# A change to a kernel

A Trainium2 kernel in Tile. Each change is traced through the code before it is run; then its result is given, and at the end why.

## The inputs

From the reference program:

~~~python
D_MODEL = 1024
BATCH = 1
SEQ = 512
DEPTH = 2
DEC_BATCH = 1
DEC_SEQ = 512
PAST_LEN = 128
RET_WIDTH = D_MODEL // 2
RET_HEADS = 4
RET_HEAD_DIM = RET_WIDTH // RET_HEADS
HY_WIDTH = D_MODEL // 4
POOL_WIDTH = D_MODEL // 4
POOL_GROUPS = 4
POOL_GROUP_DIM = POOL_WIDTH // POOL_GROUPS
POOL_WINDOWS = (2, 4, 8, 16)
IN_WIDTH = 4 * RET_WIDTH + 3 * HY_WIDTH + POOL_WIDTH
CHUNK = 128
ROPE_THETA = 10000.0
HY_ORDER = 2
HY_EMB_BANDS = 16
HY_EMB_DIM = 1 + 2 * HY_EMB_BANDS
HY_FILTER_HIDDEN = 64
HY_MIN_DECAY = math.log(1e-2) / 1.5
HY_MAX_DECAY = math.log(1e-2) / 0.3
D_FF = 2816
PLE_DIM = 256
EPS = 1e-6
kernel_name = "hybrid_retention_hyena_pool_encoder"
~~~

The reference program's inputs, by name, type and shape:

~~~text
x_prompt: float32 [1, 512, 1024]
x_sample: float32 [1, 512, 1024]
p_prompt: float32 [2, 1, 512, 256]
p_sample: float32 [2, 1, 512, 256]
norm_mix: float32 [2, 1024]
w_in: float32 [2, 1024, 3072]
ret_decay_fwd: float32 [2, 4]
ret_decay_bwd: float32 [2, 4]
ret_gn: float32 [2, 512]
hy_short_conv: float32 [2, 3, 768]
hy_w1: float32 [2, 33, 64]
hy_b1: float32 [2, 64]
hy_freq: float32 [2, 64]
hy_w2: float32 [2, 64, 64]
hy_b2: float32 [2, 64]
hy_w3: float32 [2, 64, 1024]
hy_bias: float32 [2, 2, 256]
pool_w: float32 [2, 4, 64, 64]
pool_scale: float32 [2, 256]
w_out: float32 [2, 1024, 1024]
norm_ffn: float32 [2, 1024]
ffn_w_up: float32 [2, 1024, 5632]
ffn_conv: float32 [2, 3, 2816]
ffn_w_down: float32 [2, 2816, 1024]
ple_w: float32 [2, 256, 1024]
ple_gate_w: float32 [2, 1024, 1024]
ple_norm: float32 [2, 1024]
norm_final: float32 [1024]
~~~

## The kernel

This version passes the check below. Parts that the changes do not touch are left out, as marked.

~~~python
from contextlib import ExitStack
import numpy as np
import concourse.bass as bass
import concourse.tile as tile
from concourse import mybir
from concourse._compat import with_exitstack
F32 = mybir.dt.float32
F16 = mybir.dt.float16
ACTF = mybir.ActivationFunctionType
ALU = mybir.AluOpType
PSUM = bass.MemoryType.PSUM
DRAM = bass.MemoryType.DRAM
T = 512
DM = 1024
NB = DM // 128
DEPTH = 2
HEADS = 4
DFF = 2816
NPAIR = DFF // 128
PARTS = [(0, 6), (6, 12), (12, 18), (18, 22)]
JOINT = 3
HYW = 256
EPS = 1e-6
WS = 64.0
QS = 8.0
PS = 8.0
VS = 4.0
MIXS = 16.0
FFS = 8.0
RS = 64.0
KS = 16384.0
LAG = 5
PLAIN = 3
LOOSE = {"fg": 2, "fu": 2, "o7": 1, "s7": 1, "q0": 1}
SOON = 100
GATED = 8
START = (5.0, 14.0, 3.0)
EARLY = "pl1"
FILTERS = (("r", 0), ("n", 0), ("i", 0), ("i", 1), ("r", 2), ("r", 3), ("i", 2), ("i", 3), ("r", 1))
LAT = {
    "cs": (0.9, 8.0),
    "h": (0.0, 8.0),
    "hb": (0.0, 13.0),
    "pool": (0.0, 15.0),
    "fold": (0.0, 7.0),
    "tok": (0.9, 4.0),
# ... lines 47 to 50 left out
    "ov": (2.6, 5.0),
    "mixr": (0.0, 7.5),
    "x": (0, 3.0),
    "act": (0, 2.5),
    "xs": (0.0, 1.5),
    "e": (0.0, 3.0),
    "xf": (0.0, 4.0),
    "xfb": (0.0, 9.0),
    "tot": (7.0, 8.0),
    "rec": (2.0, 0.0),
    "recip": (8.5, 4.0),
    "pace": (0.0, 2.0),
    "sin": (14.0, 17.0),
}
AHEAD = 21.0
WBUFS = 9
RBUFS = 4
V_NMIX, V_NFFN, V_PLE, V_GN, V_HYC, V_FC, V_PSC, V_LGF, V_LGB, V_END = 0, 8, 16, 24, 28, 46, 112, 114, 118, 122
def tile_order():
    names = ["v00", "v01", "v10", "v11"]
    for h, more in enumerate((["hy0", "hy1", "hy2", "hy3"], ["hy4", "hy5", "pl0"], ["pl1"], [])):
        names += [f"q{h}", f"k{h}", f"g{h}"] + more
    names += [f"o{m}" for m in range(NB)]
    for j in range(PLAIN):
        names += [f"fg{j}", f"fu{j}"]
    tiles, steps = list(names), list(names)
    for j in range(PLAIN, NPAIR):
        tiles += [f"fg{j}", f"fu{j}"]
        seven = [f"f{j}.{q}" for q in range(7)]
        if j == PLAIN:
            steps += seven
        else:
            last = steps.pop(cut)
            steps[cut:cut] = [seven[0], last, seven[1], seven[2]]
            steps += seven[3:]
        cut = len(steps) - 1
        for t, (a, b) in enumerate(PARTS):
            if j == b - 1 and t < JOINT:
                tiles += [f"e{x}{t}_{i}" for i in range(NB // 2) for x in "ab"]
                for i in range(NB // 2 + 1):
                    now, old = ([f"e{t}_{k}.{q}" for q in range(7)] for k in (i, i - 1))
                    if i == 0:
                        steps += now[:5]
                    elif i < NB // 2:
                        steps += [now[0], old[5], now[1], now[2], old[6], now[3], now[4]]
                    else:
                        steps += old[5:]
            elif j == b - 1:
                ds = [f"d{t}_{m}" for m in range(NB)]
                tiles += ds
                steps += ds
    more = ["p0", "p1"] + [f"s{m}" for m in range(NB)]
    return tiles + more, steps + more
def step_time(name):
    if name[0] == "e":
        a, b = PARTS[int(name[1])]
        return 0.3225 * (b - a)
    if "." in name:
        return 2.58
    if name[0] == "d":
        a, b = PARTS[int(name[1])]
        return 1.29 * (b - a)
    return 10.3
TILES, STEPS = tile_order()
TILE_AT = {n: i for i, n in enumerate(TILES)}
STEP_AT = {n: i for i, n in enumerate(STEPS)}
NT, NS = len(TILES), len(STEPS)
class Trunk:
    def __init__(self, ctx, tc, io, dbg=None, depth=DEPTH):
        self.tc, self.nc, self.io, self.dbg, self.depth = tc, tc.nc, io, dbg or {}, depth
        pool = lambda name, bufs, **k: ctx.enter_context(tc.tile_pool(name=name, bufs=bufs, **k))
        self.cp = pool("const", 1)
        self.wr = pool("wraw", RBUFS)
        self.wp = pool("wsplit", WBUFS)
        self.gp = pool("gen", 70)
        self.pp = pool("pad", 4)
        self.dp = pool("decay", 2)
        self.sp = pool("stat", 12)
        self.ps = pool("psum", 8, space=PSUM)
        self.dr = pool("dram", 1, space=DRAM)
        self.wt = {}
        self.plan_weights()
    def g(self, shape=(128, T), dt=F32, name="g"):
        return self.gp.tile(list(shape), dt, tag="g", name=name)
    def bank(self, shape=(128, T), dt=F32, name="ps"):
        return self.ps.tile(list(shape), dt, tag="ps", name=name)
    def act(self, out, in_, func=ACTF.Copy, **k):
        return self.nc.scalar.activation(out=out, in_=in_, func=func, **k)
    def stt(self, out, in0, scalar, in1, op0=ALU.mult, op1=ALU.add):
        return self.nc.vector.scalar_tensor_tensor(out=out, in0=in0, scalar=scalar, in1=in1, op0=op0, op1=op1)
    def tt(self, out, in0, in1, op, eng=None):
        return (eng or self.nc.vector).tensor_tensor(out=out, in0=in0, in1=in1, op=op)
    def ts(self, out, in0, s1, s2=None, op0=ALU.mult, op1=None, eng=None):
        k = {} if op1 is None else {"op1": op1}
        return (eng or self.nc.vector).tensor_scalar(out=out, in0=in0, scalar1=s1, scalar2=s2, op0=op0, **k)
    def load(self, out, in_):
        self.nc.sync.dma_start(out=out, in_=in_)
    def store(self, out, in_):
        self.nc.scalar.dma_start(out=out, in_=in_)
    def split(self, hi, lo, src, scale=1.0, eng=None):
        self.act(hi, src, scale=scale)
        if isinstance(scale, float) and scale == 1.0:
            self.tt(lo, src, hi, ALU.subtract, eng)
        else:
            self.stt(lo, src, scale, hi, ALU.mult, ALU.subtract)
    def dump(self, name, ap):
        if name in self.dbg:
            self.nc.sync.dma_start(out=self.dbg[name], in_=ap)
    def plan_weights(self):
        self.raws, self.pieces, self.need, self.at = [], [], [], []
        clock, wants = 0.0, []
        for i in range(self.depth * NS):
            l, name = divmod(i, NS)
            name = STEPS[name]
            j, _, q = name.partition(".")
            if not q:
# ... lines 167 to 169 left out
            else:
                if q == "0":
                    self.raws += [(l, r) for r in self.raw_names(j)]
                    self.pieces += [(self.piece_pair, l, j, k) for k in range(4)]
                wants.append((self.piece_pair, l, j, (0, 2, 2, 3, 3, 3, 3)[int(q)]))
            self.at.append(clock)
            clock += step_time(name)
        where = {p[1:]: k for k, p in enumerate(self.pieces)}
        for w in wants:
            self.need.append(max(self.need[-1:] + [where[w[1:]] + 1]))
        self.first = None
        self.wnext = self.lnext = self.freed = 0
        self.live, self.rawt = [], {}
    def room(self):
        here = min(self.pos)
        self.live = [u for u in self.live if u >= here]
        return len(self.live) < WBUFS
    def prep(self, i):
        while self.wnext < self.need[i]:
            assert self.room()
            self.piece()
        k = i
        while k + 1 < len(self.at):
            frm = min(self.pos) if "." in STEPS[(k + 1) % NS] else i
            if self.at[k + 1] > self.at[frm] + AHEAD:
                break
            k += 1
        while self.wnext < self.need[k] and self.room():
            self.piece()
    def piece(self):
        p = self.pieces[self.wnext]
        if self.first is not None and self.wnext < GATED:
            with self.tc.issue_after(self.first.ins):
                p[0](*p[1:])
        else:
            p[0](*p[1:])
        self.wnext += 1
        self.load_raws()
    def wtile(self, l, last):
        self.live.append(l * NS + STEP_AT[last])
        return self.wp.tile([128, 2, 1024], F16, tag="wspl", name="wspl")
    def width(self, name):
        if name[0] not in "de":
            return 1024
        a, b = PARTS[int(name[1 if name[0] == "d" else 2])]
        return (b - a) * 128
    def raw_names(self, j):
        return ("fg" + j[1:], "fu" + j[1:]) if j[0] == "f" else ("ea" + j[1:], "eb" + j[1:])
    def load_raws(self, ahead=RBUFS):
        while self.lnext < min(self.freed + ahead, len(self.raws)):
            l, name = self.raws[self.lnext]
            n = self.width(name)
            raw = self.wr.tile([128, 1024], F32, tag="wraw", name="wraw")
            self.load(raw[:, :n], self.io["w"][l * NT + TILE_AT[name]][:, :n])
            self.rawt[l, name] = raw
            self.lnext += 1
    def piece_tile(self, l, name):
        n = self.width(name)
        raw = self.rawt.pop((l, name))
        spl = self.wtile(l, name)
        if 2 <= self.wnext < GATED:
            self.act(raw[:, :n], raw[:, :n], scale=WS)
            self.split(spl[:, 0, :n], spl[:, 1, :n], raw[:, :n], 1.0, self.nc.gpsimd)
        else:
            self.split(spl[:, 0, :n], spl[:, 1, :n], raw[:, :n], WS)
        self.wt[l, name] = spl
        self.freed += 1
    def piece_pair(self, l, j, k):
        names, gq = self.raw_names(j), self.nc.gpsimd
        g, u = (self.rawt[l, n] for n in names)
        n = self.width(names[0]) // 2
        a11, a12, a21, a22 = g[:, 0:n], g[:, n:2 * n], u[:, 0:n], u[:, n:2 * n]
        if k == 2:
            self.tt(a22, a21, a22, ALU.add, gq)
            self.tt(a21, a11, a21, ALU.subtract, gq)
        elif k == 3:
            self.tt(a11, a22, a11, ALU.subtract, gq)
            self.tt(a12, a12, a11, ALU.subtract, gq)
        src, qs = ((g, (0, 2)), (a22, (6,)), (u, (5, 1)), (g, (3, 4)))[k]
        w, c = self.wtile(l, f"{j}.{(2, 6, 5, 4)[k]}"), len(qs) * n
        self.split(w[:, 0, 0:c], w[:, 1, 0:c], src[:, 0:c], WS)
        for i, q in enumerate(qs):
            self.wt[l, f"{j}.{q}"] = w[:, :, i * n:(i + 1) * n]
        if k == 3:
            self.freed += 2
            for n in names:
                del self.rawt[l, n]
    def weight(self, l, name, *ss):
        i = l * NS + STEP_AT[name]
        for s in ss:
            self.pos[s] = i
        self.prep(i)
        return self.wt[l, name]
    def mm3(self, out, w, xs, n=8, order=None):
        order = list(order or range(n))
        wv = w[:, :, 0:n * 128].rearrange("p l (k f) -> p l k f", k=n)
        for i, kb in enumerate(order):
            first, last = i == 0, i == len(order) - 1
            x = xs[kb]
            self.nc.tensor.matmul(out, wv[:, 0, kb, :], x[:, 0], start=first, stop=False)
            self.nc.tensor.matmul(out, wv[:, 0, kb, :], x[:, 1], start=False, stop=False)
            self.nc.tensor.matmul(out, wv[:, 1, kb, :], x[:, 0], start=False, stop=last)
    def pass3(self, out, lh, ll, rh, rl, first, last):
        self.nc.tensor.matmul(out, lh, rh, start=first, stop=False)
        self.nc.tensor.matmul(out, lh, rl, start=False, stop=False)
        self.nc.tensor.matmul(out, ll, rh, start=False, stop=last)
    def rsqrt(self, src, n, scale):
        st = lambda nm: self.sp.tile([128, 16], F32, tag="st", name=nm)[:, :n]
        t, y = st("t"), st("y")
        self.ts(t, src, scale, EPS, ALU.mult, ALU.add)
        self.tt(y, t, self.mhalf[:, :n], ALU.pow, self.nc.gpsimd)
        return y
    def sumsq(self, acc, x, scale=1.0, eng=None):
        sq = self.g(name="sq")
        self.act(sq, x, ACTF.Square, scale=scale)
        if acc is None:
            return sq
        new = self.g(name="acc")
        self.tt(new, acc, sq, ALU.add, eng)
        return new
    def load_first(self):
        nc, cp, io = self.nc, self.cp, self.io
        self.ident = cp.tile([128, 128], F32, name="ident")
        self.ident16 = cp.tile([128, 128], F16, name="ident16")
        self.ones = cp.tile([128, 128], F32, name="ones")
        nc.vector.memset(self.ones, 1.0)
        self.mhalf = cp.tile([128, 4], F32, name="mhalf")
        nc.vector.memset(self.mhalf, -0.5)
        self.load(self.ident, io["ident"])
        nc.vector.tensor_copy(self.ident16, self.ident)
        self.identr = cp.tile([128, 128], F16, name="identr")
        self.ts(self.identr, self.ident, 1.0 / RS)
        self.vec = [cp.tile([128, V_END], F32, name=f"vec{l}") for l in range(self.depth)]
        self.load(self.vec[0], io["vec"][0])
        self.rope = cp.tile([128, 2, T], F32, name="rope")
    def consts(self):
        nc, cp, io = self.nc, self.cp, self.io
        self.fcw, self.hcw, self.pscale, self.gns = [], [], [], []
        for l in range(1, self.depth):
            self.load(self.vec[l], io["vec"][l])
        for l in range(self.depth):
            v = self.vec[l]
            f = cp.tile([128, 108], F32, name=f"scaled{l}")
            self.ts(f[:, 0:18], v[:, V_HYC:V_HYC + 18], 1.0 / WS)
            self.ts(f[:, 18:84], v[:, V_FC:V_FC + 66], 1.0 / WS)
            self.ts(f[:, 84:86], v[:, V_PSC:V_PSC + 2], MIXS)
            self.ts(f[:, 86:90], v[:, V_GN:V_GN + 4], MIXS / (PS * VS))
            self.hcw.append(f[:, 0:18])
            self.fcw.append(f[:, 18:84])
            self.pscale.append(f[:, 84:86])
            self.gns.append(f[:, 86:90])
        self.nfin = cp.tile([128, NB], F32, name="nfin")
        self.load(self.nfin, io["nfin"])
        self.ddec = self.dr.tile([self.depth, HEADS, 128, 896], F32, name="ddec")
        self.ksp = self.dr.tile([9, 128, T], F32, name="ksp")
        self.xsp = self.dr.tile([2, NB, 128, T], F32, name="xsp")
    def log_sigmoid(self, out, x, n):
        st = lambda nm: self.sp.tile([128, 16], F32, tag="st", name=nm)[:, :n]
        ax, y, s, z, p = st("ax"), st("yy"), st("ss"), st("zz"), st("pp")
        self.ts(ax, x, -1.0)
        self.tt(ax, ax, x, ALU.min)
# ... lines 331 to 343 left out
    def decay_thread(self, l, ev):
        nc, io = self.nc, self.io
        dpm = [[self.g(name="dpm")[:, 0:448] for _ in range(2)] for _ in range(2)]
        for c in range(2):
            for k in range(2):
                self.load(dpm[c][k], io["dpm"][:, k, c * 448:(c + 1) * 448])
        lg = self.cp.tile([128, 8], F32, name=f"lg{l}")
        self.log_sigmoid(lg, self.vec[l][:, V_LGF:V_LGF + 8], 8)
        yield 0.0, 4.0
        for h in range(HEADS):
            for c in range(2):
                d = self.g(name="dect")[:, 0:448]
                self.ts(d, dpm[c][1], lg[:, 4 + h:5 + h])
                self.stt(d, dpm[c][0], lg[:, h:h + 1], d)
                self.act(d, d, ACTF.Exp)
                self.store(out=self.ddec[l, h][:, c * 448:(c + 1) * 448], in_=d)
# ... lines 360 to 375 left out
    def filter_thread(self, l, ev):
        nc, io = self.nc, self.io
# ... lines 378 to 408 left out
        S = [self.g([128, 2, HYW], name=f"fs{j}") for j in range(4)]
        D = [self.g([128, 2, HYW], name=f"fd{j}") for j in range(4)]
# ... lines 411 to 454 left out
        S = D = tot = X = dst = None
# ... lines 456 to 493 left out
    def take_filters(self, kh):
        self.kr = [kh["r", k] for k in range(4)]
        self.kd = [kh["i", k] for k in range(4)]
        self.kn = kh["n", 0]
    def conv3(self, p, w, j, n):
        c = self.g(name="conv")
        self.act(c, p, ACTF.Copy, scale=w[:, n + j:n + j + 1])
        self.stt(c[:, 1:T], p[:, 0:T - 1], w[:, j:j + 1], c[:, 1:T])
        self.stt(c[:, 0:T - 1], p[:, 1:T], w[:, 2 * n + j:2 * n + j + 1], c[:, 0:T - 1])
        return c
    def fold(self, c):
        ab = self.g([128, 2, 256], name="ab")
        self.tt(ab[:, 0], c[:, 0:256], c[:, 511:255:-1], ALU.add)
        self.tt(ab[:, 1], c[:, 0:256], c[:, 511:255:-1], ALU.subtract)
        s = self.g([128, 2, 2, 256], F16, name="abs")
        self.split(s[:, 0], s[:, 1], ab)
        return s
# ... lines 511 to 549 left out
    def inverse(self, y, cb):
# ... lines 551 to 563 left out
        out = self.g(name="yv")
        self.stt(out[:, 0:256], p[:, 0], 1.0 / 512, qs, ALU.mult, ALU.add)
        self.stt(out[:, 511:255:-1], p[:, 0], 1.0 / 512, qs, ALU.mult, ALU.subtract)
        return out
    def load_dft(self, l):
        if l > 0:
            kh = {}
            for i, key in enumerate(FILTERS):
                kh[key] = self.g(name="khat")
                self.load(kh[key], self.ksp[i])
            self.take_filters(kh)
        self.fwd, self.inv = [], []
        for i in range(4):
            f = self.g([128, 2, 2, 256], F16, name="fwd")
            self.load(f, self.io["dft_f"][i])
            self.fwd.append(f)
        for i in range(4):
            f = self.g([128, 2, 2, 256], F16, name="inv")
            self.load(f, self.io["dft_i"][i])
            self.inv.append(f)
    def pooling(self, p, b, rc):
        nc = self.nc
        gq = nc.gpsimd
        pad = lambda nm: self.pp.tile([128, 528], F32, tag="pad", name=nm)
        u = pad("pu")
        gq.memset(u[:, 0:8], 0.0)
        gq.memset(u[:, 520:528], 0.0)
        self.act(u[:, 8:520], p, scale=1.0 / WS)
        w2 = pad("pw2")
        self.tt(w2[:, 1:528], u[:, 0:527], u[:, 1:528], ALU.add, gq)
        w4 = pad("pw4")
        self.tt(w4[:, 2:527], w2[:, 1:526], w2[:, 3:528], ALU.add, gq)
        lo, hi = w2, w4
        if b == 1:
            w8 = pad("pw8")
            self.tt(w8[:, 4:525], w4[:, 2:523], w4[:, 6:527], ALU.add, gq)
            self.tt(w2[64:128, 8:520], w8[64:128, 4:516], w8[64:128, 12:524], ALU.add, gq)
            lo, hi = w8, w2
        m = self.g(name="pm")
        self.tt(m[0:64, :], lo[0:64, 8:520], rc[0:64, :], ALU.mult, gq)
        self.tt(m[64:128, :], hi[64:128, 8:520], rc[64:128, :], ALU.mult, gq)
        self.tt(m, m, u[:, 8:520], ALU.subtract, gq)
        return m
    def rotate(self, p):
        sw = self.g(name="sw")
        self.act(sw[0:64, :], p[64:128, :])
        self.act(sw[64:128, :], p[0:64, :])
        t = self.g(name="rt")
        self.tt(t, p, self.rope[:, 0], ALU.mult)
        self.tt(sw, sw, self.rope[:, 1], ALU.mult, self.nc.gpsimd)
        self.tt(t, t, sw, ALU.add, self.nc.gpsimd)
        r = self.g([128, 2, T], F16, name="qk")
        self.split(r[:, 0], r[:, 1], t)
        return r
    def values(self, l, hf, h, s, tp, out):
        wa, wb = self.weight(l, f"v{hf}0", s), self.weight(l, f"v{hf}1", s)
        wv = [w.rearrange("p l (k f) -> p l k f", k=4) for w in (wa, wb)]
        p = self.bank([128, 2, 256], name="vp")
        for i in range(2):
            tok = slice((tp * 2 + i) * 128, (tp * 2 + i + 1) * 128)
            for kb in range(8):
                w = wv[kb // 4]
                self.pass3(p[:, i], h[kb][:, 0, tok], h[kb][:, 1, tok], w[:, 0, kb % 4], w[:, 1, kb % 4], kb == 0, kb == 7)
        pv = p.rearrange("p i (h e) -> p (i h) e", h=2)
        mu = self.sp.tile([128, 16], F32, tag="st", name="mu")[:, 0:4]
        self.nc.vector.tensor_reduce(out=mu, in_=pv, axis=mybir.AxisListType.X, op=ALU.add)
        self.ts(mu, mu, -VS / (WS * 128))
        t = self.g([128, 4, 128], name="vc")
        self.stt(t, pv, VS / WS, mu.rearrange("p (a o) -> p a o", o=1).to_broadcast([128, 4, 128]), ALU.mult, ALU.add)
        v = self.g([128, 2, 4, 128], F16, name="v")
        self.split(v[:, 0], v[:, 1], t)
        out.append(v)
    def norm_steps(self, acc, scale, out):
        nc = self.nc
        with self.tc.high_priority(offset=SOON):
            cs = self.bank(name="cs")
            for b in range(4):
                nc.tensor.matmul(cs[:, b:b + 1], acc[:, b * 128:(b + 1) * 128], self.ones[:, 0:1], start=True, stop=True)
            r = self.rsqrt(cs[:, 0:4], 4, scale)
            rr = self.sp.tile([128, 2, 4], F16, tag="st", name="rr2")
            self.ts(rr[:, 0], r, RS)
            self.stt(rr[:, 1], r, RS, rr[:, 0], ALU.mult, ALU.subtract)
        yield LAT["cs"]
        rb = self.bank(name="rb")
        for b in range(4):
            for i in range(2):
# ... lines 650 to 653 left out
    def h_steps(self, s, x, acc, gain, h, keep=None):
# ... lines 655 to 657 left out
        with self.tc.high_priority(offset=SOON):
            for m in range(NB):
                t = self.g(name="hn")
                self.stt(t, x[m], gain[:, m:m + 1], out[0], ALU.mult, ALU.mult)
                hm = self.g([128, 2, T], F16, name="h")
                self.act(hm[:, 0], t)
                lo = self.tt(hm[:, 1], t, hm[:, 0], ALU.subtract, self.nc.gpsimd if m % 2 else None)
                if m == 7 and self.first is None:
                    self.first = lo
                h.append(hm)
                if keep is not None:
                    keep.append(t)
        yield LAT["h" if keep is None or s == 0 else "hb"]
        self.threads[s].urgent = False
    def pool_thread(self, l, b, m, u, pw, mix, ev):
        yield LAT["pool"]
        q = self.bank(name="pq")
        self.nc.tensor.matmul(q, pw, m, start=True, stop=True)
        out = self.g([128, 2, T], F16, name="mixp")
        self.split(out[:, 0], out[:, 1], q, self.pscale[l][:, b:b + 1])
        mix[6 + b] = out
        yield 0.86, 2.0
        ev.set()
    def hyena_thread(self, l, hy, evs, mix, ev):
        yield evs[0:2]
        ab = [self.fold(hy[cb]) for cb in range(2)]
# ... lines 684 to 710 left out
    def head_thread(self, l, hd, qk, v, sg, dec, mix, ev):
        yield LAT["qk"]
        pt = []
        for kb in range(4):
            p = self.bank(name="sc")
            kk = slice(kb * 128, (kb + 1) * 128)
            k, q = qk["k"], qk["q"]
            self.pass3(p, k[:, 0, kk], k[:, 1, kk], q[:, 0], q[:, 1], True, True)
            t = self.g(name="st")
            self.stt(t, p, PS / (QS * QS * 128.0 ** 0.5), dec[:, (3 - kb) * 128:(3 - kb) * 128 + T], ALU.mult, ALU.mult)
            s = self.g([128, 2, T], F16, name="pt")
            self.split(s[:, 0], s[:, 1], t)
            pt.append(s)
        yield LAT["pt"]
        p = self.bank(name="ov")
        for kb in range(4):
            vt = v[hd // 2][kb // 2]
            j = (kb % 2) * 2 + hd % 2
            self.pass3(p, vt[:, 0, j], vt[:, 1, j], pt[kb][:, 0], pt[kb][:, 1], kb == 0, kb == 3)
        sq = self.g(name="sq")
        self.act(sq, p, ACTF.Square, scale=1.0 / (PS * VS))
        t = self.g(name="rr")
        self.stt(t, p, self.gns[l][:, hd:hd + 1], sg, ALU.mult, ALU.mult)
        yield LAT["ov"]
        out = []
        yield from self.norm_steps(sq, 1.0 / 128, out)
        self.tt(t, t, out[0], ALU.mult)
        mx = self.g([128, 2, T], F16, name="mixr")
        self.split(mx[:, 0], mx[:, 1], t)
        mix[hd] = mx
        yield LAT["mixr"]
        ev.set()
    def main_thread(self, s):
        nc, io = self.nc, self.io
        me = self.threads[s]
        x = []
        acc = None
        for m in range(NB):
            t = self.g(name="x")
            nc.sync.dma_start(out=t, in_=io["x"][s, m])
            x.append(t)
        yield 0.0, 0.0
        for m in range(NB):
            acc = self.sumsq(acc, x[m])
        yield 0.0, 0.0
        for l in range(self.depth):
            vec = self.vec[l]
            h = []
            yield from self.h_steps(s, x, acc, vec[:, V_NMIX:V_NMIX + NB], h)
            x = None
            if s == 0 and l > 0:
                yield [self.ffn[l - 1].over]
            hw = self.hcw[l]
            mix = [None] * NB
            done = []
            hy, hev = [], [Event() for _ in range(6)]
            v = []
            for name in TILES[:TILE_AT["o0"]]:
                if name[0] == "v":
                    if name[2] == "0":
                        v.append([])
                        for tp in range(2):
                            self.values(l, int(name[1]), h, s, tp, v[-1])
                            yield 5.2, 0.0
                    continue
                if name == EARLY and s == 0 and l + 1 < self.depth:
                    self.spawn(self.filter_thread(l + 1, self.khat_ev[l + 1]))
                p = self._proj(l, name, h, s)
                if name[:2] == "hy":
                    if name == "hy0" and s == 0:
                        self.load_dft(l)
                    j = int(name[2])
                    hy.append(self.conv3(p, hw, j, 6))
                    yield 5.15, 0.0
                    hev[j].set(self.clock + 3.0)
                    if j == 0:
                        done.append(Event())
                        self.spawn(self.hyena_thread(l, hy, hev, mix, done[-1]))
                elif name[:2] == "pl":
                    b = int(name[2])
                    if b == 0:
                        pw = self.g(name="poolw")
                        self.load(pw[:, 0:256], io["poolw"][l])
                    rc = self.g(name="rc")
                    self.load(rc, io["rcnt"][b])
                    m = self.pooling(p, b, rc)
                    yield 5.15, 0.0
                    done.append(Event())
                    self.spawn(self.pool_thread(l, b, m, None, pw[:, b * 128:(b + 1) * 128], mix, done[-1]))
                elif name[0] == "q":
                    qk = {"q": self.rotate(p)}
                    yield 5.15, 0.0
                elif name[0] == "k":
                    qk["k"] = self.rotate(p)
                    yield 5.15, 0.0
                else:
                    hd = int(name[1])
                    sg = self.g(name="sg")
                    self.act(sg, p, ACTF.Sigmoid, scale=1.0 / WS)
                    self.stt(sg, p, 1.0 / WS, sg, ALU.mult, ALU.mult)
                    if hd == 0:
                        yield [self.decay_ev[l]]
                    dec = self.dp.tile([128, 896], F32, tag="dec", name="dec")
                    nc.sync.dma_start(out=dec, in_=self.ddec[l, hd])
                    yield 5.15, 0.0
                    done.append(Event())
                    self.spawn(self.head_thread(l, hd, qk, v, sg, dec, mix, done[-1]))
            h = None
            yield done
            src = io["x"] if l == 0 else self.xsp
            x = []
            acc = None
            for m in range(NB):
                t = self.g(name="x")
                self.load(t, src[s, m])
                p = self._proj(l, f"o{m}", mix, s)
                self.stt(t, p, 1.0 / (WS * MIXS), t)
                acc = self.sumsq(acc, t)
                x.append(t)
                me.urgent = m == 7
                yield 5.15, (0.0 if m < 7 else LAT["x"][1])
            mix = None
            h = []
            f = self.ffn[l]
            yield from self.h_steps(s, x, acc, vec[:, V_NFFN:V_NFFN + NB], h, f.hn[s])
            f.h[s], f.x[s] = h, x
            if s == 1:
                self.ffn_sums(f)
            for j in range(PLAIN):
                c = self.conv3(self._proj(l, f"fg{j}", h, s), self.fcw[l], j, NPAIR)
                self.act(c, c, ACTF.Gelu_apprx_tanh)
# ... lines 842 to 848 left out
            else:
                yield from self.ffn_joint(l, f)
                f.done.set(self.clock)
                yield 0.0, 0.0
            acts, t = f.acts[s], len(PARTS) - 1
            f.acts[s] = None
            pe = []
            for k in range(2):
                pin = self.g(name="pin")
                self.load(pin, io["p"][l, s, k])
                q = self.g([128, 2, T], F16, name="psp")
                self.split(q[:, 0], q[:, 1], pin)
                pe.append(q)
            for m in range(NB):
                self.down(l, t, m, s, acts, x)
                yield 0.645 * len(acts), 0.0
            acts = None
            xs = []
            for m in range(NB):
                t = self.g([128, 2, T], F16, name="xs")
                self.split(t[:, 0], t[:, 1], x[m])
                xs.append(t)
            yield LAT["xs"]
            e = []
            acc = None
            for m in range(NB):
                w = self.weight(l, f"p{m // 4}", s)[:, :, (m % 4) * 256:(m % 4 + 1) * 256]
                p = self.bank(name="pe")
                self.mm3(p, w, pe, n=2)
                t = self.g(name="e")
# ... lines 879 to 915 left out
    def gated(self, f, s, c, up):
        self.stt(c, up, FFS / WS, c, ALU.mult, ALU.mult)
        def part(t):
            at = self.g([128, 2, T], F16, name="at")
            self.split(at[:, 0], at[:, 1], t)
            return at
# ... lines 922 to 930 left out
        if (s, k) != (1, 0):
            right({(0, 0): 0, (0, 1): 2, (1, 1): 4}[s, k], c)
        if "t1" not in wide and (0, 0) in wide and (1, 0) in wide:
            wide["t1"] = wide[0, 0]
            self.tt(wide[0, 0], wide[1, 0], wide[0, 0], ALU.subtract)
            right(1, wide[0, 0])
        if "t2" not in wide and "t1" in wide and (1, 1) in wide:
            self.tt(wide[1, 0], wide[1, 1], wide[1, 0], ALU.subtract)
            right(5, wide[1, 0])
            wide["t2"] = wide[1, 1]
            self.tt(wide[1, 1], wide[1, 1], wide[0, 0], ALU.subtract)
            right(3, wide[1, 1])
        if "t2" in wide and (0, 1) in wide:
            self.tt(wide[0, 1], wide[0, 1], wide[1, 1], ALU.subtract)
            right(6, wide[0, 1])
            del f.wide[e]
    def ffn_sums(self, f):
        (a, b), gq = f.hn, self.nc.gpsimd
        f.sums = [[], [], [], []]
        def part(i, t):
            o = self.g([128, 2, T], F16, name="hs")
            self.split(o[:, 0], o[:, 1], t)
            f.sums[i].append(o)
        for k in range(4):
            self.tt(a[k], b[k], a[k], ALU.subtract, gq if k % 2 else None)
            part(0, a[k])
        for k in range(4):
            self.tt(b[k], b[k + 4], b[k], ALU.subtract, gq)
            self.tt(b[k + 4], b[k + 4], a[k], ALU.subtract)
            part(1, b[k + 4])
        for k in range(4):
            part(2, b[k])
        for k in range(4):
            self.tt(a[k + 4], a[k + 4], b[k + 4], ALU.subtract, gq)
            part(3, a[k + 4])
        f.hn = None
    def down(self, l, t, m, s, acts, x):
        p = self._proj(l, f"d{t}_{m}", acts, s, n=len(acts))
        self.stt(x[m], p, 1.0 / (WS * FFS), x[m])
    def ffn_joint(self, l, f):
        nc, fcw = self.nc, self.fcw[l]
        b11, b21, b22 = f.h[0][0:4], f.h[0][4:8], f.h[1][4:8]
        t1, t2, t3, t4 = f.sums
        f.h = f.sums = None
        right = (b11, t1, b21, t2, b22, t3, t4)
        state = {}
        first = STEP_AT[f"f{PLAIN}.0"]
        end = STEP_AT[f"d{len(PARTS) - 1}_0"]
        for name in STEPS[first:end]:
            j, q = name.split(".")
            q = int(q)
            w = self.weight(l, name, 0, 1)
            st = state.setdefault(j, {})
            if q in (0, 1, 2):
                st["XYZ"[q]] = self.bank(name=name[0] + "xyz"[q])
            p = st["XYZXYXX"[q]]
            if name[0] == "e":
                t, i = int(j[1]), int(j[3])
                xs = [f.right[q][e] for e in range(PARTS[t][0] // 2, PARTS[t][1] // 2)]
                self.product(p, w, xs, q < 3)
                s, m = ((0, 0), (1, 1), (0, 0), (1, 0), (1, 0), (1, 1), (0, 1))[q]
                x = f.x[s][2 * i + m]
                self.stt(x, p, 1.0 / (WS * FFS), x)
                if q in (2, 4):
                    del st["Z" if q == 2 else "Y"]
                if q == 6:
                    del state[j]
                if i == NB // 2 - 1:
                    for e in range(PARTS[t][0] // 2, PARTS[t][1] // 2):
                        del f.right[q][e]
                st = p = xs = x = None
                yield step_time(name), 0.0
                continue
            key, j = j, int(j[1:])
            self.product(p, w, right[q], q < 3)
            if q == 0:
                st["r1"] = self.g(name="r1")
                self.act(st["r1"], p)
            elif q == 1:
                st["r5"] = self.g(name="r5")
                self.act(st["r5"], p)
            elif q == 2:
                self.tt(st["r1"], p, st["r1"], ALU.add)
                st["c0"] = self.conv3(st.pop("r1"), fcw, j, NPAIR)
                self.act(st["c0"], st["c0"], ACTF.Gelu_apprx_tanh)
                del st["Z"]
            elif q == 3:
                st["r2"] = self.g(name="r2")
                self.act(st["r2"], p)
            elif q == 4:
                self.tt(st["r2"], p, st["r2"], ALU.add)
                st["c1"] = self.conv3(st.pop("r2"), fcw, j, NPAIR)
                self.act(st["c1"], st["c1"], ACTF.Gelu_apprx_tanh)
                del st["Y"]
            elif q == 5:
                self.tt(st["r5"], p, st["r5"], ALU.add)
                self.gated(f, 1, st.pop("c1"), st.pop("r5"))
            else:
                self.gated(f, 0, st.pop("c0"), p)
                del state[key]
            st = p = None
            yield 2.58, 0.0
    def product(self, out, w, xs, first):
        n = len(xs)
        for kb in range(n):
            wh, wl = (w[:, i, kb * 128:(kb + 1) * 128] for i in range(2))
            mm = lambda a, b, start=False, stop=False: self.nc.tensor.matmul(
                out, a, b, start=start, stop=stop, skip_group_check=not first)
            mm(wh, xs[kb][:, 0], start=first and kb == 0)
            mm(wh, xs[kb][:, 1])
            mm(wl, xs[kb][:, 0], stop=kb == n - 1)
    def ple_thread(self, e, acc, vec, ev):
        yield LAT["e"]
        out = []
        yield from self.norm_steps(acc, 1.0 / DM, out)
        for m in range(NB):
            self.stt(e[m], e[m], vec[:, V_PLE + m:V_PLE + m + 1], out[0], ALU.mult, ALU.mult)
        yield 0.0, 1.0
        ev.set()
    def spawn(self, gen):
        t = Thread(gen, len(self.threads))
        t.ready = self.clock
        self.threads.append(t)
        return t
    def schedule(self, mains):
        for t in mains:
            t.main = True
        while True:
# ... lines 1059 to 1062 left out
            for t in live:
                if t.wait is not None:
# ... lines 1065 to 1067 left out
                    t.wait = None
                lag = LAG + LOOSE.get(STEPS[self.pos[0] % NS][:2], 0)
                if t is mains[0] and not mains[1].over and self.pos[0] - self.pos[1] >= lag:
                    continue
                able.append(t)
            now = [t for t in able if t.ready <= self.clock + 0.05]
            if not now:
                first = min(t.ready for t in able)
                now = [t for t in able if t.ready <= first + 0.05]
            now.sort(key=lambda t: (t.main and not t.urgent, t.at))
            t = now[0]
            self.clock = max(self.clock, t.ready)
            t.step(self)
    def _proj(self, l, nm, h, s, n=8):
        p = self.bank(name=nm)
        self.mm3(p, self.weight(l, nm, s), h, n=n)
        return p
    def run(self):
        self.threads = []
        self.clock = 0.0
        self.pos = [0, 0]
        self.decay_ev = [Event() for _ in range(self.depth)]
        self.khat_ev = [Event() for _ in range(self.depth)]
        self.ffn = [Ffn() for _ in range(self.depth)]
        a = self.spawn(self.main_thread(0))
        b = self.spawn(self.main_thread(1))
        self.load_first()
        a.step(self)
        a.step(self)
        self.load_raws(2)
        f = self.spawn(self.filter_thread(0, self.khat_ev[0]))
        f.step(self)
        b.step(self)
        self.load_raws()
        self.load(self.rope, self.io["rope"])
        self.consts()
        self.piece()
        self.piece()
        for _ in range(3):
            a.step(self)
        b.step(self)
        self.clock = 0.0
        a.ready, b.ready, f.ready = START
        b.urgent = True
        for l in range(self.depth):
            self.spawn(self.decay_thread(l, self.decay_ev[l])).ready = 25.0 + 400.0 * l
        self.schedule([a, b])
class Ffn:
    def __init__(self):
        self.h, self.x, self.hn, self.sums = [None, None], [None, None], [[], []], None
        self.acts, self.done = [[], []], Event()
        self.count, self.wide, self.right = [0, 0], {}, [{} for _ in range(7)]
        self.over = Event()
class Event:
    def __init__(self):
        self.time = None
        self.owner = None
    def set(self, time=None):
        self.time = Thread.now if time is None else time
class Thread:
    now = 0.0
    def __init__(self, gen, at):
        self.gen, self.at, self.ready, self.wait, self.over, self.main = gen, at, 0.0, None, False, False
        self.urgent = False
    def step(self, k):
        Thread.now = max(self.ready, k.clock)
        try:
            r = next(self.gen)
        except StopIteration:
            self.over = True
            return
        if isinstance(r, list):
            self.wait = list(r)
        else:
            k.clock += r[0]
            self.ready = k.clock + r[1]
@with_exitstack
def trunk_kernel(ctx: ExitStack, tc: tile.TileContext, io, dbg=None, depth=DEPTH):
    k = Trunk(ctx, tc, io, dbg, depth)
    with tc.manual_schedule(engines={mybir.EngineType.PE, mybir.EngineType.SP}):
        k.run()
def _parts(a):
    hi = a.astype(np.float16)
    lo = (a - hi.astype(np.float64)).astype(np.float16)
    return hi, lo
def tables():
# ... lines 1154 to 1158 left out
    ang = (np.arange(T, dtype=f4)[:, None] * inv[None, :]).astype(np.float64)
    cos, sin = np.cos(ang).T * (QS / WS), np.sin(ang).T * (QS / WS)
    out["rope"] = np.stack([np.concatenate([cos, cos]), np.concatenate([-sin, sin])], 1).astype(f4)
    delta = np.arange(896)[None, :] - 384 - np.arange(128)[:, None]
    out["dpm"] = np.stack([np.maximum(delta, 0), np.maximum(-delta, 0)], 1).astype(f4)
# ... lines 1164 to 1223 left out
    def put(l, name, m):
        k = m.shape[0] // 128
        v = m.reshape(k, 128, m.shape[1]).transpose(1, 0, 2).reshape(128, -1)
        w[l, TILE_AT[name], :, :v.shape[1]] = v
# ... lines 1228 to 1283 left out
def kernel(**inputs):
# ... lines 1285 to 1287 left out
    arrays, io = {}, {}
    for name, v in pack(inputs).items():
        arrays[f"in_{name}"] = v
        io[name] = nc.dram_tensor(f"in_{name}", v.shape, mybir.dt.from_np(v.dtype), kind="ExternalInput").ap()
    io["y"] = nc.dram_tensor("out_y", (2, NB, 128, T), F32, kind="ExternalOutput").ap()
# ... lines 1293 to 1298 left out
~~~

## The check

Each version is built for the chip and then run in the instruction-level simulator with its race detector on. The run must end, and the outputs must be finite and agree with the reference within bounds. A version can fail by a data race, a semaphore race, a deadlock, NaN or inf, wrong values, a read of memory that it has not written, or a refusal by the build. The simulator fills memory that was never written with NaN and refuses most reads of bytes that still belong to an earlier tile. Tile gives a tile its slot at its first write; tiles of one tag take their slots in the order in which the code first writes them, while other ready work may be reordered; a deadlock over slots is found when the kernel is built. The race detector takes semaphore waits and drains, with what follows from them, as order. Queue order serves between TensorE's matmuls and transposes, except in the row-tile case below; on another engine it does not order a compute instruction's write after an earlier compute instruction's read, whatever the distance. It also counts as data races, when nothing orders them, two engines on one PSUM bank and 32-partition quadrant, reads included; two matmuls from different row tiles of one tiling mode into one bank and quadrant; and two Pool instructions in which different Q7 cores both read or both write the same 16 partitions, the cores being counted from each operand's start partition. A wait on an engine's compute instruction covers its earlier compute instructions. Most reads of SBUF or PSUM bytes last written under another tensor's name are refused, padding included.

## Change 1, to the kernel above

~~~diff
--- before.py
+++ after.py
@@ -66,6 +66,12 @@
 WBUFS = 9
 RBUFS = 4
 V_NMIX, V_NFFN, V_PLE, V_GN, V_HYC, V_FC, V_PSC, V_LGF, V_LGB, V_END = 0, 8, 16, 24, 28, 46, 112, 114, 118, 122
+def lace(pairs):
+    out = []
+    for a, b in zip(pairs, pairs[1:] + [None]):
+        out += [f"{a}.{q}" for q in ((0, 1, 2) if a == pairs[0] else ())] + [f"{a}.3", f"{a}.4"]
+        out += [f"{b}.0", f"{a}.5", f"{b}.1", f"{b}.2", f"{a}.6"] if b else [f"{a}.5", f"{a}.6"]
+    return out
 def tile_order():
     names = ["v00", "v01", "v10", "v11"]
     for h, more in enumerate((["hy0", "hy1", "hy2", "hy3"], ["hy4", "hy5", "pl0"], ["pl1"], [])):
@@ -74,31 +80,20 @@
     for j in range(PLAIN):
         names += [f"fg{j}", f"fu{j}"]
     tiles, steps = list(names), list(names)
+    pairs = []
     for j in range(PLAIN, NPAIR):
         tiles += [f"fg{j}", f"fu{j}"]
-        seven = [f"f{j}.{q}" for q in range(7)]
-        if j == PLAIN:
-            steps += seven
-        else:
-            last = steps.pop(cut)
-            steps[cut:cut] = [seven[0], last, seven[1], seven[2]]
-            steps += seven[3:]
-        cut = len(steps) - 1
+        pairs.append(f"f{j}")
         for t, (a, b) in enumerate(PARTS):
-            if j == b - 1 and t < JOINT:
-                tiles += [f"e{x}{t}_{i}" for i in range(NB // 2) for x in "ab"]
-                for i in range(NB // 2 + 1):
-                    now, old = ([f"e{t}_{k}.{q}" for q in range(7)] for k in (i, i - 1))
-                    if i == 0:
-                        steps += now[:5]
-                    elif i < NB // 2:
-                        steps += [now[0], old[5], now[1], now[2], old[6], now[3], now[4]]
-                    else:
-                        steps += old[5:]
-            elif j == b - 1:
-                ds = [f"d{t}_{m}" for m in range(NB)]
-                tiles += ds
-                steps += ds
+            if j == b and t < JOINT:
+                down = [f"e{t}_{i}" for i in range(NB // 2)]
+                tiles += [f"e{x}{d[1:]}" for d in down for x in "ab"]
+                pairs += down if t < JOINT - 1 else down[:-1]
+    pairs.append(f"e{JOINT - 1}_{NB // 2 - 1}")
+    steps += lace(pairs)
+    last = [f"d{len(PARTS) - 1}_{m}" for m in range(NB)]
+    tiles += last
+    steps += last
     more = ["p0", "p1"] + [f"s{m}" for m in range(NB)]
     return tiles + more, steps + more
 def step_time(name):
@@ -122,7 +117,7 @@
         self.cp = pool("const", 1)
         self.wr = pool("wraw", RBUFS)
         self.wp = pool("wsplit", WBUFS)
-        self.gp = pool("gen", 70)
+        self.gp = pool("gen", 72)
         self.pp = pool("pad", 4)
         self.dp = pool("decay", 2)
         self.sp = pool("stat", 12)
@@ -235,7 +230,7 @@
         self.wt[l, name] = spl
         self.freed += 1
     def piece_pair(self, l, j, k):
-        names, gq = self.raw_names(j), self.nc.gpsimd
+        names, gq = self.raw_names(j), None if j == f"f{PLAIN}" else self.nc.gpsimd
         g, u = (self.rawt[l, n] for n in names)
         n = self.width(names[0]) // 2
         a11, a12, a21, a22 = g[:, 0:n], g[:, n:2 * n], u[:, 0:n], u[:, n:2 * n]
@@ -301,7 +296,10 @@
         self.ts(self.identr, self.ident, 1.0 / RS)
         self.vec = [cp.tile([128, V_END], F32, name=f"vec{l}") for l in range(self.depth)]
         self.load(self.vec[0], io["vec"][0])
-        self.rope = cp.tile([128, 2, T], F32, name="rope")
+    def load_rope(self):
+        self.rope = [self.g(name="rope") for _ in range(2)]
+        for i, t in enumerate(self.rope):
+            self.load(t, self.io["rope"][:, i])
     def consts(self):
         nc, cp, io = self.nc, self.cp, self.io
         self.fcw, self.hcw, self.pscale, self.gns = [], [], [], []
@@ -609,8 +607,8 @@
         self.act(sw[0:64, :], p[64:128, :])
         self.act(sw[64:128, :], p[0:64, :])
         t = self.g(name="rt")
-        self.tt(t, p, self.rope[:, 0], ALU.mult)
-        self.tt(sw, sw, self.rope[:, 1], ALU.mult, self.nc.gpsimd)
+        self.tt(t, p, self.rope[0], ALU.mult)
+        self.tt(sw, sw, self.rope[1], ALU.mult, self.nc.gpsimd)
         self.tt(t, t, sw, ALU.add, self.nc.gpsimd)
         r = self.g([128, 2, T], F16, name="qk")
         self.split(r[:, 0], r[:, 1], t)
@@ -773,6 +771,8 @@
                             self.values(l, int(name[1]), h, s, tp, v[-1])
                             yield 5.2, 0.0
                     continue
+                if name == "q0" and s == 0 and l > 0:
+                    self.load_rope()
                 if name == EARLY and s == 0 and l + 1 < self.depth:
                     self.spawn(self.filter_thread(l + 1, self.khat_ev[l + 1]))
                 p = self._proj(l, name, h, s)
@@ -816,6 +816,8 @@
                     done.append(Event())
                     self.spawn(self.head_thread(l, hd, qk, v, sg, dec, mix, done[-1]))
             h = None
+            if s == 1:
+                self.rope = None
             yield done
             src = io["x"] if l == 0 else self.xsp
             x = []
@@ -983,14 +985,20 @@
             st = state.setdefault(j, {})
             if q in (0, 1, 2):
                 st["XYZ"[q]] = self.bank(name=name[0] + "xyz"[q])
+            last = name == STEPS[end - 1]
+            if last:
+                st["X"] = self.bank(name="ew")
             p = st["XYZXYXX"[q]]
             if name[0] == "e":
                 t, i = int(j[1]), int(j[3])
                 xs = [f.right[q][e] for e in range(PARTS[t][0] // 2, PARTS[t][1] // 2)]
-                self.product(p, w, xs, q < 3)
+                self.product(p, w, xs, q < 3 or last)
                 s, m = ((0, 0), (1, 1), (0, 0), (1, 0), (1, 0), (1, 1), (0, 1))[q]
                 x = f.x[s][2 * i + m]
                 self.stt(x, p, 1.0 / (WS * FFS), x)
+                if q == 5 and STEPS[end - 1] == f"{j}.6":
+                    x = f.x[0][2 * i + 1]
+                    self.stt(x, p, 1.0 / (WS * FFS), x)
                 if q in (2, 4):
                     del st["Z" if q == 2 else "Y"]
                 if q == 6:
@@ -1099,7 +1107,7 @@
         f.step(self)
         b.step(self)
         self.load_raws()
-        self.load(self.rope, self.io["rope"])
+        self.load_rope()
         self.consts()
         self.piece()
         self.piece()
~~~

### Trace

1. The hunks, in order.
- `lace`: new; interleaves the seven steps of consecutive pairs.
- `tile_order`: e pairs of part t now follow `f{b}`; `e2_3` goes last; d tiles follow. Touches `TILES`, `STEPS`, the lifetimes of tags "wspl", "wraw", "ps", "g".
- Pool "gen": 70 to 72 slots.
- `piece_pair`: the fp32 sums of pair `f3` run on VectorE.
- `load_rope`: the const tile [128, 2, 512] fp32 becomes two "g" tiles.
- `rotate`: reads `self.rope[0]`, `self.rope[1]`.
- `main_thread`: reloads rope at `q0` for l > 0; stream 1 sets `self.rope = None`.
- `ffn_joint`: fresh bank "ew" for the last step; one extra `stt` at q == 5.
- `run`: calls `load_rope`.

2. The step list. Pairs: f3 f4 f5 f6, e0_0..e0_3, f7..f12, e1_0..e1_3, f13..f18, e2_0..e2_2, f19 f20 f21, e2_3: 19 + 12 = 31 pairs, as before. The lace begins f3.0 f3.1 f3.2 f3.3 f3.4 f4.0 f3.5 f4.1 f4.2 f3.6 f4.3 and ends f21.4 e2_3.0 f21.5 e2_3.1 e2_3.2 f21.6 e2_3.3 e2_3.4 e2_3.5 e2_3.6. Each pair gets q = 0..6 once, in rising order. `STEPS[end - 1]` is "e2_3.6". `put` and `load_raws` both index through `TILE_AT`, so the new tile order is consistent on both sides.

3. Are the right operands ready? e0_0.0 follows f6.4; it reads `f.right[0][e]` for e = 0..2, activations 0..5. Activation 5 is finished by `gated` at f5.5 and f5.6, both issued before f6.3. Likewise f11.6 precedes e1_0.0 and f17.6 precedes e2_0.0. `del f.right[q][e]` fires at i == 3, the last user; for part 2 this is `e2_3`, still last. `gated` calls keep the order c1 of j, c0 of j, c1 of j+1. The lines of `gated` that file activations are left out.

4. Bank algebra. "XYZXYXX": X takes q0, q3, q5, q6. Destinations: q0 to x[0][2i], q3 to x[1][2i], q5 to x[1][2i+1], q6 to x[0][2i+1]. Before, q6 added P0+P3+P5+P6 to x[0][2i+1]. For `e2_3` now: at q5, `STEPS[end - 1] == f"{j}.6"` holds, and the extra `stt` adds X = P0+P3+P5 to x[0][7]; q6 writes P6 into "ew" with `first` true, hence `start=True`, and adds it. The sum is the same. The extra `stt` has one PSUM input and sits behind the regular VectorE read of the same bank, on a different destination tile.

5. Do interleaved groups share a bank? The Trainium skill, "PSUM — Partial Sum Buffer", states that a second `first_mm` in one bank clears an open group's bits. Each `self.bank` is [128, 512] fp32, a whole bank, and live tiles are distinct, so b.0's start clears nothing of a's X.

6. PSUM count. At b.0: X_a live (Y_a last read at a.4), X_b new. At b.2: X_a, X_b, Y_b, Z_b = 4. At the end: X, then "ew" = 2. Well under 8, leaving room for side threads.

7. Weight slots, the critical count. `room` demands fewer than 9 live entries with last step ≥ `min(self.pos)`. Piece last uses: k0 at .2, k1 at .6, k2 at .5, k3 at .4. `need` for b.0 is k0; for b.1, k0..k2; b.2 needs k3. At b.0: a's k1, k2, plus b's k0 = 3. At b.1: a's k1, b's k0..k2 = 4. At b.2: a k1 plus four of b = 5. Lookahead stops at `self.room()`, and pieces are made in order, so any piece mandatory later either exists or finds at most 5 live. At a.5: `need` is a running maximum and adds nothing. At the tail, d tiles take one slot each. The assertion holds in the joint phase where `pos[0] == pos[1]`; entry at f3.0 is unchanged.

8. Raw slots. A pair holds 2 of 4 raw slots until k3; `load_raws` runs to `freed + 4`, so b's raws are loaded while a's are held. Pairs are consumed strictly in sequence, so `self.rawt[l, n]` exists at b's k0. Width of `ea2_3`: `name[2]` = "2", 6·128 = 768, n = 384, c ≤ 768 ≤ 1024.

9. `piece_pair` for `f3`: `gq` is None, `tt` falls to `nc.vector`. Both inputs are SBUF fp32 from partition 0, one quadrant start. Tile draws the dependencies on `g` and `u` against ScalarE's `split` reads whatever the engine.

10. SBUF. Two more slots add 2 × 2048 = 4096 B per partition; the const rope, 2·512·4 = 4096 B, is gone. Net zero, provided a "g" slot is 2 KiB, which every printed shape gives.

11. Rope lifetime in Python order. Layer 0: `load_rope` in `run` precedes any `rotate`. Can stream 1 clear it while stream 0 still rotates? Stream 1 reaches the line after g3. Stream 0 starts first; the scheduler limits only stream 0's lead. With both able, the sort key `t.at` prefers stream 0, and projection steps yield latency 0.0, so stream 0 stays ready. It blocks at `decay_ev` for g0, where stream 1 blocks too. Stream 0 therefore passes k3 first. Layer 1: stream 0 waits on `self.ffn[l - 1].over`, then runs four `values` steps before `q0`. Could stream 1 reach `q0` first and index None? Where `over` is set lies in lines left out. If it is set before stream 1 finishes its layer-0 tail, stream 0 wakes earlier and advances until it leads by `lag`. `v` weights are shared, and `room` keeps slots by `min(pos)`. The printed lines put stream 0 ahead. The reload comes after stream 1's layer-0 rotates, since the joint FFN lies between.

12. "g" slots. Rope holds two of 72 during the mixer only: 70 remain, as before. In the FFN all 72 are free. What grows there? Delaying e pairs by one f pair keeps the activation 6 parts live: a few extra tiles beside 3 × 7 = 21 right tiles. Postponing `e2_3` keeps 21 right tiles of part 2 through f19..f21, next to x (16), right operands b11, b21, b22, t1..t4 (28) and activations of part 3 (up to 2 × 3) plus r, c temporaries (about 5): 21 + 16 + 28 + 6 + 5 = 76 at face value. Against this, `right(q)` tiles may be narrower or x parked; the earlier version at e2 held 21 + 16 + 28 = 65 plus temporaries within 70. At e2_0 both versions hold 65. At f21 the new version adds activations 18..20 for two streams (6) and c0, c1, r: 65 + 6 + 3 = 74 if each right is a full tile. The names `wide[s, k]` and left-out lines decide whether the count of 21 is right. Also b12 = `f.h[1][0:4]` is released already, and filter tiles are spilled to `ksp`. The total cannot be formed exactly; it lies near 72.

13. Recount at f21.4: x 16, operands 28, part-2 rights 21, activations 18, 19 for both streams 4, activation 20: c1 at f20.5 and c0 at f20.6, 2 more; c0, c1, r5 of f21: 3, with a conv temporary while r2 is live: 1. Total 75, before `at` temporaries. This rests on 7 full [128, 2, 512] fp16 tiles per e, which `product` confirms: `xs[kb][:, 0]` feeds a 512-column bank. Above 72, later allocations wait for releases that come only at e2_3, issued later on the fixed PE order.

14. Forecast. Bank algebra, weights, space and operands close. The printed lines give about 75 live "g" tiles against 72 near f21; the filing of activations is unseen, yet each term follows from printed reads. A slot deadlock at build is the likeliest first failure; a rope None at build is second.

Verdict before the run: it deadlocks (chance of passing: 42 in 100).

### Result

The version passed the check. It also gave the right result on a Trainium2 chip.

## Why change 1 passed

A near version deadlocked:

~~~text
DeadlockException: Deadlock detected!
Tile conv_8966 (needed by I-8967, InstActivation from kernel.py::133) is waiting for a slot of tag 'g' of pool 'gen' (bufs=70); all of that tag's slots are held by at_7423, at_7427, at_7887, at_7891, at_7895, at_7954, at_7958, at_8089, at_8093, at_8168, at_8172, at_8176, at_8235, at_8239, at_8370, at_8374, at_8449, at_8453, at_8457, at_8516, at_8520, at_8591, at_8641, conv_8912, h_4893, h_4898, h_4903, h_4908, h_4913, h_4918, h_4923, h_4928, h_5200, h_5205, h_5210, h_5215, hs_5323, hs_5327, hs_5331, hs_5335, hs_5340, hs_5345, hs_5350, hs_5355, hs_5358, hs_5361, hs_5364, hs_5367, hs_5371, hs_53 [cut]
[cut]
~~~

From that version to this one:

~~~diff
--- before.py
+++ after.py
@@ -118,5 +118,5 @@
         self.wr = pool("wraw", RBUFS)
         self.wp = pool("wsplit", WBUFS)
-        self.gp = pool("gen", 70)
+        self.gp = pool("gen", 72)
         self.pp = pool("pad", 4)
         self.dp = pool("decay", 2)
@@ -297,5 +297,8 @@
         self.vec = [cp.tile([128, V_END], F32, name=f"vec{l}") for l in range(self.depth)]
         self.load(self.vec[0], io["vec"][0])
-        self.rope = cp.tile([128, 2, T], F32, name="rope")
+    def load_rope(self):
+        self.rope = [self.g(name="rope") for _ in range(2)]
+        for i, t in enumerate(self.rope):
+            self.load(t, self.io["rope"][:, i])
     def consts(self):
         nc, cp, io = self.nc, self.cp, self.io
@@ -605,6 +608,6 @@
         self.act(sw[64:128, :], p[0:64, :])
         t = self.g(name="rt")
-        self.tt(t, p, self.rope[:, 0], ALU.mult)
-        self.tt(sw, sw, self.rope[:, 1], ALU.mult, self.nc.gpsimd)
+        self.tt(t, p, self.rope[0], ALU.mult)
+        self.tt(sw, sw, self.rope[1], ALU.mult, self.nc.gpsimd)
         self.tt(t, t, sw, ALU.add, self.nc.gpsimd)
         r = self.g([128, 2, T], F16, name="qk")
@@ -769,4 +772,6 @@
                             yield 5.2, 0.0
                     continue
+                if name == "q0" and s == 0 and l > 0:
+                    self.load_rope()
                 if name == EARLY and s == 0 and l + 1 < self.depth:
                     self.spawn(self.filter_thread(l + 1, self.khat_ev[l + 1]))
@@ -812,4 +817,6 @@
                     self.spawn(self.head_thread(l, hd, qk, v, sg, dec, mix, done[-1]))
             h = None
+            if s == 1:
+                self.rope = None
             yield done
             src = io["x"] if l == 0 else self.xsp
@@ -1101,5 +1108,5 @@
         b.step(self)
         self.load_raws()
-        self.load(self.rope, self.io["rope"])
+        self.load_rope()
         self.consts()
         self.piece()
~~~

The tight place is tag "g" after `e2_3` is moved last. In the near version `conv_8966` waits for a slot with `bufs=70`. The message lists 23 `at_` tiles, 12 `h_`, `conv_8912` and `hs_` tiles before the cut. This likely is f19.4: 21 part-2 rights, 2 tiles of activation 18, 28 operands, 16 x, c0, r5 and r2 make 70, and c1 is the 71st. That deadlock is found at build, so no program results.

`self.gp = pool("gen", 72)` clears it. The 4096 B come from dropping the const rope tile, and the rope tiles are not read in the FFN.

Counted from the code, the total is 71 at f19.4, 72 at f20.2 and 73 on paper at f20.4. The deciding rule is Tile's: a slot returns once the tile's last accessor ends. f21.0 is next in the TensorE order, writes only PSUM and is the last reader of `right[0]`, so four `b11` slots return and the conv proceeds.

With 70 slots f21.0 is out of reach: f20.3 must follow `self.act(st["r1"], p)`, whose first write queues behind the blocked conv. No run with a pool of 71 is shown.

The trace in hindsight. Step 13 went wrong: "Recount at f21.4: x 16, operands 28 ... Total 75". It assumed that all 28 operand tiles stay live to the end of the joint phase. `self.product(p, w, right[q], q < 3)` shows f21.q to be the last reader of `right[q]`, so `b11`, `t1`, `b21` and `t2` are finished before f21.4. The count there is at most 16 + 12 + 21 + 6 + 4 = 59, and 55 when c1 is written, since the matmuls of f21.4 have by then finished with `b22`.

Its claim that releases "come only at e2_3" is false, since they begin at f21.0. The 76 and 74 of step 12 share the error, and step 14 builds its forecast on the same 75. Step 7 is also false in "b.2 needs k3": `(0, 2, 2, 3, 3, 3, 3)[int(q)]` gives k2 for q = 2, so k3 is first needed at b.3 and the mandatory count at b.2 is 4, not 5; the limit of 9 holds either way. No step counted f19.4 to f20.4, where the peak lies, or asked whether TensorE can run past a waiting allocation.

The second fault named, `self.rope` being None at `q0`, is absent: this version built and ran.

To carry over. When a reordering lengthens tile lifetimes in a shared pool tag, count live tiles step by step and drop each one at its last accessor. Where the count exceeds `bufs`, check whether an instruction that needs no slot of that tag can still run and free some before calling a deadlock.
